# A change to a kernel

A Trainium2 kernel in Tile. Each change is traced through the code before it is run; then its result is given, and at the end why.

## The inputs

From the reference program:

~~~python
D_MODEL = 1024
BATCH = 1
SEQ = 256
DEPTH = 1
HEAD_DIM = 64
GDN_HEADS = 6
GDN_CONV = 4
GDN_CHUNK = 64
GDN_WIDTH = GDN_HEADS * HEAD_DIM
NSA_HEADS = 6
NSA_KV_HEADS = 2
NSA_GROUP = NSA_HEADS // NSA_KV_HEADS
NSA_WIDTH = NSA_HEADS * HEAD_DIM
NSA_KV_WIDTH = NSA_KV_HEADS * HEAD_DIM
CMP_LEN = 32
CMP_STRIDE = 16
CMP_HIDDEN = 256
SEL_BLOCK = 64
SEL_TOPK = 16
WINDOW = 512
Q_BLOCK = 128
FORCED_SCORE = 1e4
POOL_WINDOWS = (2, 4, 8, 16)
POOL_GROUP_DIM = 64
POOL_WIDTH = 4 * POOL_GROUP_DIM
D_MIX = GDN_WIDTH + NSA_WIDTH + POOL_WIDTH
IN_SPLITS = (3 * GDN_WIDTH, GDN_WIDTH, GDN_HEADS, GDN_HEADS, NSA_WIDTH, 6 * NSA_KV_WIDTH, 3 * NSA_HEADS, POOL_WIDTH)
D_IN = 3 * GDN_WIDTH + GDN_WIDTH + GDN_HEADS + GDN_HEADS + NSA_WIDTH + 6 * NSA_KV_WIDTH + 3 * NSA_HEADS + POOL_WIDTH
D_FF = 4 * D_MODEL
EPS = 1e-6
N_MIXERS = 4
RMS_EPS = 1e-6
N_MOD = 6
SB_HEADS = 16
SB_HEAD_DIM = D_MODEL // SB_HEADS
SB_QBLOCK = 128
GLA_HEADS = 4
GLA_DK = D_MODEL // (2 * GLA_HEADS)
def setup_inputs(seed=0):
    out = dict(first_inputs(seed))
    for name, value in second_inputs(seed + 1).items():
        if name != "x":
            out[name + "_2"] = value
    return out
def setup_inputs(seed=0):
    import zlib
    import numpy as np
    out = dict(_drawn_inputs(seed))
    spreads = {}
    factors = {'norm_mix': 3.71,
     'gdn_norm': 8.0,
     'nsa_q_norm': 8.0,
     'nsa_k_norm': 8.0,
     'cmp_pos': 4.035,
     'norm_ffn': 3.506,
     'ada_b_2': 6.147,
     'norm_g_2': 6.465,
     'final_g_2': 8.37,
     'moe_b_grp_2': 8.0,
     'moe_b_exp_2': 22.449}
    for name, (base, spread) in spreads.items():
        noise = np.random.default_rng([zlib.crc32(name.encode()), seed]).standard_normal(out[name].shape)
        drawn = base * np.exp(spread * noise) if base else spread * noise
        out[name] = __import__('jax').numpy.asarray(drawn.astype(out[name].dtype))
    for name, factor in factors.items():
        out[name] = (out[name] * factor).astype(out[name].dtype)
    return out
~~~

## The kernel

This version passes the check below. Parts that the changes do not touch are left out, as marked.

~~~python
from contextlib import ExitStack, contextmanager
import numpy as np
import concourse.bass as bass
import concourse.tile as tile
from concourse import mybir
F32 = mybir.dt.float32
F32R = mybir.dt.float32r
BF = mybir.dt.bfloat16
I32 = mybir.dt.int32
AF = mybir.ActivationFunctionType
OP = mybir.AluOpType
AX = mybir.AxisListType
PSUM = bass.MemoryType.PSUM
T = 256
# ... lines 15 to 20 left out
TILES = ((0, 0), (1, 0), (0, 1), (1, 1))
WARM = 30
EDGE = 14
# ... lines 24 to 30 stand in the diff
    [(_QKV, 512)],
    [(_QKV + 512, 512)],
    [(_QKV + 1024, 128), (_B, 6), (_A, 6), (_GT, 18), (_U, 256)],
# ... lines 34 to 37 left out
SB_CHUNKS = (("v", 0), ("qk", 0), ("qk", 1), ("qk", 2), ("v", 1), ("qk", 3))
SB_END = ((2, 0, 6), (4, 0, 7), (3, 1, 5), (3, 0, 6), (3, 0, 7), (2, 1, 6), (3, 1, 7))
W_IN_N = [sum(n for _, n in r) for r in W_IN_RANGES]
# ... lines 41 to 44 left out
def _consts():
# ... lines 46 to 62 left out
    for m in (1, 2, 4, 8, 16):
        same = (i[:, None] // (2 * m)) == (i[None, :] // (2 * m))
        lv.append(same & ((i[:, None] // m) % 2 == 0) & ((i[None, :] // m) % 2 == 1))
# ... lines 66 to 69 left out
    for g, w in enumerate((2, 4, 8, 16)):
# ... lines 71 to 89 left out
def layout(inp):
# ... lines 91 to 98 left out
    a["cmp_w1"] = np.concatenate([_blocks(g["cmp_w1"][0, k], slice(None), 8).reshape(-1) for k in range(2)])
    w = g["w_out"][0].reshape(8, 128, 1024)[[6, 7, 0, 1, 2, 3, 4, 5]].reshape(2, 4, 128, 2, 512)
    a["w_out"] = w.transpose(0, 3, 2, 1, 4).reshape(-1)
    a["w_ffn1"] = np.concatenate(
        [_blocks(g["w_ffn1"][0], slice(512 * c, 512 * c + 512), 4).reshape(-1) for c in range(8)])
# ... lines 104 to 146 left out
        self.tiles, self.n = tiles, n
    def at(self, k, cols=slice(None), m=None):
# ... lines 149 to 160 left out
class Kern:
# ... lines 162 to 164 left out
        self.side = []
# ... lines 166 to 173 left out
                return pool.tile([128, 2048], F32, name="ring")
            i -= n
    @contextmanager
    def more_ring(self, name, n):
        with self.tc.tile_pool(name=name, bufs=n, reuse_waits="tile") as pool:
# ... lines 179 to 212 left out
    def split(self, w, n, eng=None, steps=1):
        nc = self.nc
        pools = self.split_p
        pool = pools[self.nsplit % len(pools)]
        self.nsplit += 1
        hi, lo = [pool.tile([128, 1024], F32R, name=z, bufs=pools.count(pool)) for z in ("whi", "wlo")]
        eng = eng or nc.vector
        for z in range(steps):
            c = slice(n // steps * z, n // steps * (z + 1))
            nc.scalar.activation(hi[:, c], w[:, c], AF.Copy)
            eng.tensor_sub(lo[:, c], w[:, c], hi[:, c].bitcast(F32))
        return hi, lo
    def beside(self):
# ... lines 226 to 228 left out
    def after(self, *ins):
        stack = ExitStack()
        for i in ins:
            stack.enter_context(self.tc.issue_after(i.ins))
        return stack
    def table(self, name):
        self.tc.keep_in_program_order(self.nc.scalar.preload_act_table_set(name))
    def warm(self, n, tag="po"):
        p = self.ps(tag, (128, 256)) if n else None
        for _ in range(n):
            self.nc.tensor.matmul(p, self.ones[:, :128], self.ones, start=True, stop=True)
# ... lines 240 to 256 left out
    def dense(self, src, off, n, halves, lhs, outs, first=True, last=True, lead=None, eng=None):
# ... lines 258 to 260 left out
        def products(p, i):
            hi, lo = parts[p]
# ... lines 263 to 285 left out
    def dense_T(self, src, off, n, rhs, outs):
        nc = self.nc
        rh, rl = rhs
        for b in range(2):
            t = self.stream(src, off + b * 128 * 4 * n, 4 * n)
            self.beside()
            for p in range(2):
                hi, lo = self.split(t[:, p * 2 * n:(p + 1) * 2 * n], 2 * n)
# ... lines 294 to 301 left out
    def dense_out(self, src, base, lhs, outs, steps, done, first=True):
        nc = self.nc
        lh, ll = lhs
        tiles, parts, seen = {}, {}, {}
# ... lines 306 to 327 left out
    def rsqrt(self, out, in_, scale, shape, tag="rs"):
        nc = self.nc
        t = self.small.tile(shape, F32, name="rs", tag=tag)
        nc.vector.tensor_scalar(t, in_, scale, EPS, op0=OP.mult, op1=OP.add)
        nc.gpsimd.tensor_tensor(out, t, self.mhalf[:shape[0], :1].to_broadcast(shape), op=OP.pow)
    def psum(self, side, **bufs):
        if side in self.pools:
# ... lines 335 to 340 left out
    def ps(self, tag, shape=(128, 512), name=None):
        pool, n = self.tags[tag]
        return pool.tile(list(shape), F32, name=name or tag, tag=tag, bufs=n)
    def ps2(self, tag="g"):
        return [self.ps(tag) for _ in range(2)]
    def run(self):
        tc, nc, a = self.tc, self.nc, self.a
        with tc.tile_pool(name="const", bufs=1, reuse_waits="tile") as self.const, \
                tc.tile_pool(name="small", bufs=4, reuse_waits="tile") as self.small, \
                tc.tile_pool(name="split", bufs=3, reuse_waits="tile") as split, \
                tc.tile_pool(name="act", bufs=1, reuse_waits="tile") as self.act, self.more_ring("ring1", 4):
# ... lines 352 to 356 left out
            with tc.tile_pool(name="dram", bufs=1, space=bass.MemoryType.DRAM) as self.dram:
                with tc.tile_pool(name="mix", bufs=1, reuse_waits="tile") as self.mix:
                    self.mixers()
                    self.psum("left", mm=2, t=1, po=1)
# ... lines 361 to 386 left out
    def norm_T(self, g0, hi, lo):
        nc = self.nc
        def pair(k0):
            for k in (k0, k0 + 1):
                g = self.vecs[:, g0 + k:g0 + k + 1]
                nc.scalar.activation(hi.at(k), self.xT[:, k, :], AF.Copy, scale=g)
                nc.vector.scalar_tensor_tensor(lo.at(k), self.xT[:, k, :], g, hi.at(k).bitcast(F32), op0=OP.mult,
                                               op1=OP.subtract)
        return Ahead(hi, pair), lo
    def hl(self, name):
        return [Act([self.act.tile([128, 4, T], F32R, name=name + z + c, tag="h" + z + c) for c in "ab"], 4)
                for z in ("hi", "lo")]
    def tmp(self, name):
        pool, tags = self.tmp_at
        tag, bufs = tags.get(name, (name, 2))
# ... lines 402 to 423 left out
    def modulate(self, i, diag, A, B, hT):
        nc = self.nc
        tk = slice(128 * i, 128 * i + 128)
        ts = []
        for n in range(2):
            p = self.ps(("t", "po")[n], (128, 4, 128))
# ... lines 430 to 433 left out
            for k in range(4):
# ... lines 435 to 437 left out
                else:
                    nc.scalar.activation(t[:, k], p[:, k], AF.Identity, scale=A[:, kk:kk + 1], bias=B[:, kk:kk + 1])
            hi, lo = hT[0].at(4 * n, tk, 4), hT[1].at(4 * n, tk, 4)
            nc.scalar.activation(hi, t, AF.Copy)
            nc.vector.tensor_sub(lo, t, hi.bitcast(F32))
            ts.append(t)
        return ts
    def mixers(self):
        nc, a, mix, const = self.nc, self.a, self.mix, self.const
# ... lines 447 to 451 left out
        self.tmp_at = mix, {"junk": ("um", 4)}
# ... lines 453 to 468 left out
        self.qT = mix.tile([128, 3, T], F32, name="qT")
        self.kT = mix.tile([128, 2, T], F32, name="kT")
        self.rq8, self.sg = {}, {}
        for c in (3, 4):
            self.w_in_chunk(c)
# ... lines 474 to 487 stand in the diff
        nc, a, mix = self.nc, self.a, self.mix
        cst = {}
        for k, n in (("selq", 18), ("okc", 32), ("negc", 32), ("blk", 384), ("lev", 192)):
            cst[k] = mix.tile([128, n], F32, name="c_" + k)
        negf = mix.tile([128, 384], F32, name="negf", tag="um", bufs=4)
# ... lines 493 to 499 left out
        self.RB = [mix.tile([128, 2, T], F32R, name="RB" + z) for z in ("hi", "lo")]
# ... lines 501 to 513 left out
    def w_in_steps(self, c):
        nc, n = self.nc, W_IN_N[c]
        outs = [self.ps("mm")[:, :n] for _ in range(2)]
        (lh, ll), off = self.hT, self.w_off
        self.w_off += D * n
        for b in range(2):
            t = self.stream(self.a["w_in"], off + b * 128 * 4 * n, 4 * n)
            parts = [self.split(t[:, p * 2 * n:(p + 1) * 2 * n], 2 * n) for p in range(2)]
            for k in range(4 * b, 4 * b + 4):
                h, l = [z[:, k % 2 * n:(k % 2 + 1) * n] for z in parts[k // 2 % 2]]
                for i in range(2):
                    tk = slice(128 * i, 128 * i + 128)
# ... lines 526 to 532 stand in the diff
        n = W_IN_N[c]
        outs = [self.ps("mm")[:, :n] for _ in range(2)]
        if c == 0:
            with self.in_order():
                self.warm(START, "g")
# ... lines 538 to 542 left out
    def w_in_out(self, c, outs):
        nc, n = self.nc, W_IN_N[c]
        for i in range(2):
            p = self.mix.tile([128, n], F32, name=f"proj{c}{i}", tag=f"proj{c % 3 if c < 5 else 5}{i}")
            r = self.rstd0[:, i:i + 1]
            if i == 0:
                nc.scalar.activation(p, outs[i], AF.Copy, scale=r)
# ... lines 550 to 552 left out
    def conv(self, c):
        nc, mix = self.nc, self.mix
# ... lines 555 to 557 left out
        for jj in js:
            m = len(jj)
            p = self.ps("g", (128, 2, T))
            for q, j in enumerate(jj):
# ... lines 562 to 566 left out
            nc.scalar.activation(pad[:, :m, 3:], p[:, :m], AF.Copy)
            acc = mix.tile([128, 2, T], F32, name="cacc", tag="tt", bufs=4)
            for q, j in enumerate(jj):
# ... lines 570 to 578 left out
    def gdn_rows(self):
        nc, mix = self.nc, self.mix
# ... lines 581 to 587 left out
        sq = mix.tile([128, 6, T], F32, name="sq", tag="X")
# ... lines 589 to 620 left out
        RB = mix.tile([6, 2, T], F32, name="RB", tag="um", bufs=4)
# ... lines 622 to 630 left out
        nc.scalar.activation(CR[:, 2:4].rearrange("p a b -> p (a b)"), sp[:, 0], AF.Exp, scale=-1.0)
# ... lines 632 to 639 left out
        hi, lo = self.RB
        nc.scalar.activation(hi[:6], RB, AF.Copy)
        nc.vector.tensor_sub(lo[:6], RB, hi[:6].bitcast(F32))
    def gdn_main(self, fill):
        nc, mix = self.nc, self.mix
        cols = self.cols
        S9 = self.S9
        UQ = mix.tile([128, 2, 2, 6, 128], F32, name="UQ", tag="UQ")
        Y = mix.tile([128, 2, 6, 128], F32, name="YY", tag="YY")
        nc.gpsimd.memset(Y, 0.0)
        U = UQ[:, :, 1]
        work = mix.tile([128, 1536], F32, name="work", tag="X")
        Ud, Xd = [work[:, 384 * z:384 * z + 384].rearrange("p (i h c) -> p i h c", i=2, h=6) for z in range(2)]
        X = work[:64, 768:1536].rearrange("p (i h c) -> p i h c", i=2, h=6)
        nc.gpsimd.memset(X, 0.0)
        Yd = mix.tile([128, 2, 6, 32], F32, name="Yd")
        lev = self.cst["lev"].rearrange("p (a b) -> p a b", a=6)
        G = [slice(32 * g, 32 * g + 32) for g in range(4)]
        hz = [slice(3 * z, 3 * z + 3) for z in range(2)]
        heads = [[(i, h) for i in range(2) for h in hs] for hs in (range(3), range(3, 6))]
        level = lambda L: lev[:, None, None, L].to_broadcast([128, 2, 3, 32])
        def masked(L, z):
            um = mix.tile([128, 2, 3, 32], F32, name="um", tag="um", bufs=4)
            nc.gpsimd.tensor_mul(um, Ud[:, :, hz[z]], level(L))
            return um
        def blocks(z, lhsT, rhs):
            p = self.ps("g", (128, 2, 3, 32))
            for i, h in heads[z]:
                for g in G:
                    nc.tensor.matmul(p[g, i, h % 3], lhsT[g, i, h % 3], rhs[g, i, h % 3], start=True, stop=True)
            return p
        for h in range(6):
            par = slice(64 * (h % 2), 64 * (h % 2) + 64)
# ... lines 673 to 678 left out
            for i in range(2):
                tk = slice(128 * i, 128 * i + 128)
                nc.tensor.matmul(pk[:, i], S9[par, 3 + h // 2, tk], S9[par, h // 2:h // 2 + 4:3, tk],
# ... lines 682 to 686 left out
            if h % 3 == 2:
                z = h // 3
                for g in range(4):
                    o, u = Ud[G[g], :, hz[z]], U[G[g], :, hz[z], G[g]]
                    if g == 3:
                        nc.scalar.activation(o, u, AF.Copy)
                    else:
                        (nc.vector, nc.vector, nc.gpsimd)[g].tensor_copy(o, u)
                um = masked(0, z)
                for i in range(2):
                    nc.vector.tensor_sub(Yd[:, i, hz[z]], level(5)[:, i], um[:, i])
                    nc.vector.transpose(Xd[:, i, hz[z]], Yd[:, i, hz[z]])
        yield
        with self.in_order():
            for L in range(1, 5):
                um = [masked(L, z) for z in range(2)]
                tt = []
                for z in range(2):
                    p = blocks(z, um[z], Xd[:, :, hz[z]])
                    next(fill, None)
                    tt.append(mix.tile([128, 2, 3, 32], F32, name="tt", tag="tt", bufs=4))
                    nc.scalar.activation(tt[z], p, AF.Copy)
                for z in range(2):
                    p = blocks(z, Yd[:, :, hz[z]], tt[z])
                    next(fill, None)
# ... lines 712 to 758 stand in the diff
        nc.gpsimd.memset(late[:, 384:1216], 0.0)
        bc = lambda z: cols[:, z, :, None].to_broadcast([128, 6, 64])
        h6 = lambda ap: ap.rearrange("p (a b) -> p a b", a=6)
        for i in range(2):
            tk = slice(128 * i, 128 * i + 128)
            v, k = vbs[i], kxs[i]
            for j0, dst, z in ((6, v, 2 + i), (3, k, 5 - i)):
# ... lines 766 to 770 left out
                    for b in range(2):
                        nc.vector.tensor_mul(v3[:, :, 3 * b], h6(p)[:, b::2], bc(z)[:, b::2])
                else:
# ... lines 774 to 779 stand in the diff
        wT = mix.tile([128, 3, 128], F32, name="wT", tag="pad", bufs=2)
        pw = self.ps("g", (128, 3, 128))
        for h in range(6):
# ... lines 783 to 788 stand in the diff
                for h in range(6):
                    nc.tensor.matmul(pu[:, 64 * h:64 * h + 128], Y[0][:, h], vb[0][:, 64 * h:64 * h + 128],
                                     start=True, stop=True, skip_group_check=True)
            else:
                for j in range(3):
                    pj = pu[:, 128 * j:128 * j + 128]
                    nc.tensor.matmul(pj, Y[1][:, 2 * j], vb[1][:, 256 * j:256 * j + 128], start=True, stop=False)
                    nc.tensor.matmul(pj, Y[1][:, 2 * j + 1], vb[1][:, 256 * j + 128:256 * j + 256],
                                     start=False, stop=False)
                    nc.tensor.matmul(pj, wT[:, j], S_bd[:, j], start=False, stop=True)
            u = mix.tile([128, 448], F32, name=f"vn{i}")
            nc.scalar.activation(u[:, :384 + 64 * (1 - i)], pu[:, :384 + 64 * (1 - i)], AF.Copy)
# ... lines 801 to 806 stand in the diff
                                 start=True, stop=True, skip_group_check=True)
            if i == 0:
                pS = self.ps("g", (128, 3, 64))
                for h in range(6):
                    par = slice(64 * (h % 2), 64 * (h % 2) + 64)
                    nc.tensor.matmul(pS[par, h // 2], kx[0][:, 64 * h:64 * h + 64], u[:, 64 * h:64 * h + 64],
# ... lines 813 to 816 left out
            if i == 0:
                nc.vector.tensor_copy(o, h6(po[:, :384]))
            else:
                pq = self.ps("g", (128, 3, 128))
                for j in range(3):
# ... lines 822 to 828 stand in the diff
            i = nc.scalar.activation(hi, ps, AF.Copy)
            self.i_lo = nc.vector.tensor_sub(lo, ps, hi.bitcast(F32))
        else:
            i = nc.scalar.activation(hi, ps, AF.Copy, scale=scale)
            nc.vector.scalar_tensor_tensor(lo, ps, scale, hi.bitcast(F32), op0=OP.mult, op1=OP.subtract)
        return i
    def gdn_out(self, i, o):
        nc, mix = self.nc, self.mix
        z = self.proj[5, i][:, 128:512].rearrange("p (a b) -> p a b", a=6)
        th = mix.tile([128, 6, 64], F32, name="zth", tag="ee", bufs=2)
        nc.scalar.activation(th, z, AF.Tanh, scale=0.5)
# ... lines 840 to 844 left out
        nc.vector.reduce_sum(ss, sq, axis=AX.X)
# ... lines 846 to 849 left out
        of = o.rearrange("p a b -> p (a b)")
# ... lines 851 to 853 left out
        tk = slice(128 * i, 128 * i + 128)
        for z, m in ((0, 2), (2, 1)):
            self.hilo(p[:, z:z + m], self.yT[0].at(2 + z, tk, m), self.yT[1].at(2 + z, tk, m))
    def nsa_prep(self, i):
        nc, mix = self.nc, self.mix
        q, p4 = self.proj[3, i][:, 0:384], self.proj[4, i]
        k4 = p4.rearrange("p (a b) -> p a b", a=4)[:, 1::2]
        tk = slice(128 * i, 128 * i + 128)
# ... lines 862 to 865 left out
        nc.vector.reduce_sum(ss, sq, axis=AX.X)
# ... lines 867 to 874 left out
        pq = self.ps("mm", (128, 3, 128))
        for g in range(3):
            nc.tensor.transpose(pq[:, g], q[:, 128 * g:128 * g + 128], self.ident)
        nc.scalar.activation(self.qT[:, :, tk], pq, AF.Copy)
        pk = self.ps("mm", (128, 2, 128))
# ... lines 880 to 882 left out
        for b in range(2):
            nc.vector.tensor_scalar(self.kT[:, b, tk], pk[:, b], self.kg[:, b + 1:b + 2], None, op0=OP.mult)
        sg = mix.tile([128, 18], F32, name=f"sg{i}")
        nc.scalar.activation(sg, self.proj[2, i][:, 140:158], AF.Tanh, scale=0.5)
        nc.vector.tensor_scalar(sg, sg, 0.5, 0.5, op0=OP.mult, op1=OP.add)
        self.sg[i] = sg
    def compress(self):
        nc, mix, a = self.nc, self.mix, self.a
# ... lines 891 to 895 left out
        for x in range(2):
            bl = mix.tile([128, 16, 32], F32, name=f"cb{x}")
            nc.gpsimd.memset(bl[:, :, 15:32:16], 0.0)
            for hd in range(2):
                p = self.ps("mm", (128, T))
# ... lines 901 to 906 left out
                for u in range(2):
                    rows = slice(64 * u, 64 * u + 64)
# ... lines 909 to 913 left out
            B.append(bl)
            yield
        ph = self.ps("mm", (128, 256))
        for b in range(2):
            w = [self.stream(a["cmp_w1"], (2 * x + b) * 128 * 2048, 2048) for x in range(2)]
            for j in range(8):
                for x in range(2):
# ... lines 921 to 927 stand in the diff
        for j in range(2):
            nc.tensor.matmul(pt[:, j], hid[:, 128 * j:128 * j + 128], fold, start=True, stop=True)
        yield
        hT = mix.tile([128, 2, 64], F32, name="chT")
        nc.scalar.activation(hT, pt, AF.Tanh, scale=0.5)
# ... lines 933 to 938 left out
        pk = self.ps("mm", (128, 64))
# ... lines 940 to 942 left out
        nc.scalar.activation(kc, pk[:32], AF.Copy, scale=0.5)
# ... lines 944 to 952 left out
        pkt = self.ps("mm", (128, 32))
# ... lines 954 to 956 left out
        yield
        pv = self.ps("mm", (128, 64))
# ... lines 959 to 964 left out
        yield
        self.pcT = mix.tile([96, T], F32, name="pcT")
        for i in range(2):
            tk = slice(128 * i, 128 * i + 128)
            pc = self.ps("mm", (128, 96))
            for g in range(3):
                nc.tensor.matmul(pc[:, 32 * g:32 * g + 32], self.qT[:, g, tk], self.kcz, start=True, stop=True)
# ... lines 972 to 978 left out
            nc.vector.reduce_max(m, s, axis=AX.X)
            nc.vector.tensor_sub(s, s, b16(m))
            nc.scalar.activation(s, s, AF.Exp)
            nc.vector.reduce_sum(m, s, axis=AX.X)
# ... lines 983 to 987 left out
            nc.vector.tensor_mul(s, s, b16(w))
            pt = self.ps("mm", (128, 128))
# ... lines 990 to 999 stand in the diff
            par = slice(64 * kv, 64 * kv + 64)
            tk = slice(128 * i, 128 * i + 128)
            nk = 128 * (i + 1)
            rq = self.rq8[i][:, 2 * g + kv:2 * g + kv + 1]
            s = self.ps("mm", (128, 2, nk))
            nc.tensor.matmul(s, self.qT[par, g, tk], self.kT[par, :, 0:nk], start=True, stop=False)
            nc.tensor.matmul(s[:, :, nk - 128:], self.identb, self.neg[:, 2:3].to_broadcast([128, 2, 128]), start=False, stop=True)
            m = self.small.tile([128, 2], F32, name="nm")
            nc.vector.reduce_max(m, s, axis=AX.X)
# ... lines 1009 to 1012 left out
            for b in range(2):
                nc.scalar.activation(P[:, b, :nk], s[:, b], AF.Exp, scale=rq,
# ... lines 1015 to 1021 left out
        def weights_T(h, i, P):
            pt = self.ps("mm", (128, 2, i + 1, 128))
            for b in range(2):
                for k in range(i + 1):
                    nc.tensor.transpose(pt[:, b, k], P[:, b, 128 * k:128 * k + 128], self.ident)
            PT = mix.tile([128, 2, 2, 128], F32, name="PT", bufs=3)
# ... lines 1028 to 1035 stand in the diff
                    for z in range(2):
                        kv = (2 * j + z) // 3
                        nc.tensor.matmul(po[j][half(z), 128 * i:128 * i + 128], v[:, 64 * kv:64 * kv + 64],
                                         PT[z][:, b, k], start=j != 1 and i + b + k == 0, stop=False,
                                         skip_group_check=True)
        def compressed(j):
            for h in (2 * j, 2 * j + 1):
                kv, g = divmod(h, 3)
                nc.tensor.matmul(po[j][half(h)], self.vblk[:, 2 * g + kv], self.pcT, start=False, stop=True,
                                 skip_group_check=True)
# ... lines 1046 to 1064 stand in the diff
        nc, mix = self.nc, self.mix
        band = mix.tile([128, 1536], F32, name="band", tag="late")
        nc.sync.dma_start(band, self.a["c_band"])
        band = band.rearrange("p (a b) -> p a b", a=4)
        pw = mix.tile([128, 2, 128], F32, name="poolw")
        nc.sync.dma_start(pw, self.a["pool_w"].rearrange("p (a b) -> p a b", a=2))
        for gp in range(2):
            p = self.ps("mm", (128, T))
            for b in range(2):
                rows = slice(64 * b, 64 * b + 64)
                u = [self.proj[2, i][:, 158 + 64 * (2 * gp + b):158 + 64 * (2 * gp + b) + 64] for i in range(2)]
                nc.tensor.matmul(p[rows], u[0], band[:, 2 * gp + b, :T], start=True, stop=False)
                nc.tensor.matmul(p[rows, 128:], u[1], band[:, 2 * gp + b, T:], start=False, stop=True)
            d = mix.tile([128, T], F32, name="pd", tag="pd", bufs=2)
            nc.vector.tensor_copy(d, p)
            p = self.ps("mm", (128, T))
            nc.tensor.matmul(p, pw[:, gp], d, start=True, stop=True)
            self.hilo(p, self.yT[0].at(gp), self.yT[1].at(gp), self.vecs[:, V_PS + gp:V_PS + gp + 1])
    def ada_start(self):
        nc, c = self.nc, self.const
        cv = self.vecs[:, V_C:V_C + 8]
        cs = c.tile([128, 8], F32, name="cs")
        nc.scalar.activation(cs, cv, AF.Tanh, scale=0.5)
        nc.vector.scalar_tensor_tensor(cs, cs, 1.0, cv, op0=OP.add, op1=OP.mult)
# ... lines 1089 to 1094 left out
    def ada(self, q, b, pool, scratch):
        nc = self.nc
        if b == 0:
            acc = self.ada_acc[q] = pool.tile([128, D], F32, name="ada")
            nc.gpsimd.memset(acc, 0.0)
            nc.sync.dma_start(acc[0:1], self.a["ada_b"][:, D * q:D * q + D])
        acc = self.ada_acc[q]
        w = self.stream(self.a["ada_w"], (4 * q + b) * 128 * 2048, 2048)
        with self.after(self.i_ffn):
            for j in range(4):
                cc, k = slice(512 * (j % 2), 512 * (j % 2) + 512), 2 * b + j // 2
                nc.vector.scalar_tensor_tensor(acc[:, cc], w[:, 512 * j:512 * j + 512], self.cs[:, k:k + 1], acc[:, cc],
                                               op0=OP.mult, op1=OP.add)
        if b == 3:
            self.ada_end(q, scratch(), "t")
    def ada_end(self, q, modr, tag):
# ... lines 1111 to 1115 left out
        nc.scalar.activation(modr, p, AF.Copy)
# ... lines 1117 to 1125 left out
    def mod_row(self, out, q):
        d, n = self.modr[q], D // len(out)
        for z, t in enumerate(out):
            self.nc.sync.dma_start(t, bass.AP(tensor=d.tensor, offset=d.offset + n * z, ap=[[0, 128], [1, n]]))
    def ffn(self):
        nc, a = self.nc, self.a
        with self.tc.tile_pool(name="ffn", bufs=2, reuse_waits="tile") as pool:
# ... lines 1133 to 1136 left out
            acc = [self.ps2() for _ in range(2)]
            fT = {}
            def up(c):
                f = [pool.tile([128, 4, T], F32R, name="f" + z) for z in ("hi", "lo")]
                fT[c] = [Act([z], 4) for z in f]
                if c == 0:
                    outs = [self.ps("mm") for _ in range(2)]
                    self.dense(a["w_ffn1"], 0, 512, 2, hT, outs, lead=self.last_T)
                    for i in range(2):
# ... lines 1146 to 1148 left out
                        p = self.ps(("t", "po")[i], (128, 4, 128))
                        for j in range(4):
                            nc.tensor.transpose(p[:, j], r[:, 128 * j:128 * j + 128], self.ident)
                        tk = slice(128 * i, 128 * i + 128)
# ... lines 1153 to 1155 left out
                outs = [self.ps("mm", (128, 2, T)) for _ in range(2)]
                self.dense_T(a["w_ffn1"], c * D * 512, 512, hT, outs)
                for z in range(2):
                    r = pool.tile([128, 512], F32, name="relu").rearrange("p (a b) -> p a b", a=2)
                    hi, lo = [t[:, 2 * z:2 * z + 2] for t in f]
                    nc.scalar.activation(r, outs[z], AF.Relu)
                    nc.scalar.activation(r, r, AF.Square)
                    nc.scalar.activation(hi, r, AF.Copy)
                    nc.vector.tensor_sub(lo, r, hi.bitcast(F32))
# ... lines 1165 to 1181 left out
            side = [lambda q=q, b=b: self.ada(q, b, pool, scratch) for q in range(4) for b in range(4)]
            self.side = [side.pop(0) if z > 3 and (z - 4) * 16 // 27 != (z - 5) * 16 // 27 and side else None
# ... lines 1184 to 1186 left out
            with self.after(self.i_up):
# ... lines 1188 to 1206 left out
    def stick(self):
        nc, a = self.nc, self.a
        hT = self.sT
        with self.tc.tile_pool(name="sb", bufs=1, reuse_waits="tile") as pool:
            self.more_split(pool, 1)
            self.tmp_at = pool, {"junk": ("zs", 4), "hmod": ("zs", 4)}
            qT, kT = {}, {}
# ... lines 1214 to 1230 left out
            oT = [pool.tile([128, 8, T], F32R, name="o" + z, tag=tg) for z, tg in (("hi", "ohi"), ("lo", "olo"))]
            aT = {}
            def proj(c):
                kind, ix = SB_CHUNKS[c]
                off = c * D * 512
                if kind == "v":
                    outs = [self.ps("mm") for _ in range(2)]
                    if c == 0:
                        self.warm(EDGE, "z")
# ... lines 1240 to 1273 stand in the diff
                    nc.tensor.matmul(cp[:, b, 0:384], trir, hi[:, b], start=True, stop=False)
                    nc.tensor.matmul(cp[:, b, 128:256], onesm, e[:, b, 256:384], start=False, stop=False)
                    nc.tensor.matmul(cp[:, b, 0:384], trir, lo[:, b], start=False, stop=True)
                nc.vector.tensor_sub(zs, zs, cp[:, :, 0:384])
                nc.scalar.activation(zs, zs, AF.Exp)
                aT[j] = zs
            def value(j):
                po = self.ps("po", (128, T))
                for b in range(2):
                    h = 2 * j + b
                    vv = [v[h // 8][i][:, 64 * (h % 8):64 * (h % 8) + 64] for i in range(2)]
                    o = po[64 * b:64 * b + 64]
                    nc.tensor.matmul(o, vv[0], aT[j][:, b, 0:256], start=True, stop=False)
# ... lines 1287 to 1293 stand in the diff
            proj(0)
            proj(1)
            for c in range(2, 6):
                kind, ix = SB_CHUNKS[c - 1]
                if c == 5:
# ... lines 1299 to 1305 left out
                    nc.vector.reduce_sum(sw, bw.rearrange("p k n -> p n k"), axis=AX.X)
                    p = self.ps("po", (128, 36))
                    nc.tensor.matmul(p, self.one.to_broadcast([128, 128]), sw, start=True, stop=True)
                    nc.vector.tensor_add(b36, b36, p)
                for j in (2 * ix, 2 * ix + 1) if kind == "qk" else ():
                    for _ in score(j):
                        pass
# ... lines 1313 to 1317 left out
            outs, g1 = [self.ps2("mm")], []
            def scored():
                oz = self.ps("z", (128, 2, 512))
                outs.append([oz[:, 0], oz[:, 1]])
                g1.extend(pool.tile([128, 512], F32, name="g1b", tag="sk", bufs=2) for _ in range(2))
# ... lines 1323 to 1327 left out
            def x_T(n, i):
                p = self.ps(("t", "po")[n], (128, 4, 128))
# ... lines 1330 to 1342 left out
            def done(n, i):
                cc = slice(512 * n, 512 * n + 512)
                t = pool.tile([128, 512], F32, name="res", tag="sq", bufs=2)
                m = 1 if (n, i) != (1, 1) else 2
                for z in range(m):
                    c = slice(512 // m * z, 512 // m * (z + 1))
# ... lines 1349 to 1361 left out
            fill = [(n, i, k) for n in range(2) for p in range(2) for i in range(2) for k in (2 * p, 2 * p + 1)]
            fill += [(n, 0, k) for n in range(2) for k in (4, 5)] + [(n, 0, k) for n in range(2) for k in (6, 7)]
            fill += [(n, 1, k) for n in range(2) for k in range(4, 8)]
            late = {j: score(j) for j in (6, 7)}
            steps = []
            for n, f, j in SB_END:
                steps += fill[:n] + [lambda f=f, j=j: value(j) if f else next(late[j], 0)]
                fill = fill[n:]
            steps.insert(steps.index((1, 0, 0)), scored)
            steps += fill
# ... lines 1372 to 1378 left out
    def route(self, pool):
# ... lines 1380 to 1385 left out
        def first_max(v, n, name):
            m, idx, oh = sm(name + "m"), sm(name + "i"), sm(name + "o", n)
            nc.vector.reduce_max(m, v, axis=AX.X)
# ... lines 1389 to 1391 left out
            nc.vector.tensor_reduce(idx, oh, axis=AX.X, op=OP.min)
# ... lines 1393 to 1399 left out
        nc.vector.reduce_sum(gs, ge, axis=AX.X)
# ... lines 1401 to 1427 left out
        ps = self.ps("t", (128, 2, NFIX))
# ... lines 1429 to 1435 left out
        pr = self.ps("po", (128, T))
# ... lines 1437 to 1474 left out
        self.slot = c.tile([128, 4, NPOS], F32, name="slot")
        pp = self.ps("po", (128, 4, NPOS))
# ... lines 1477 to 1481 left out
    def tokens(self):
        nc = self.nc
        self.h2 = [self.moe.tile([128, 2, D], F32R, name="h2" + z) for z in ("hi", "lo")]
        for i in range(2):
            r = self.rstd3[:, i]
            for n in range(2):
                cc = slice(512 * n, 512 * n + 512)
                hi, lo = [z[:, i, cc] for z in self.h2]
# ... lines 1490 to 1506 left out
            p = self.ps("mm", (128, 2, NFIX * C))
# ... lines 1508 to 1515 left out
    def gather(self, ps, G, split=False):
# ... lines 1517 to 1530 left out
        for d in range(0, 8, m):
            p = self.ps("mm", (128, m, n))
# ... lines 1533 to 1553 left out
            if split:
                hi, lo = xg[0].at(d, cols, m), xg[1].at(d, cols, m)
# ... lines 1556 to 1592 left out
    def up(self, p, G, xg, o, e=None, beside=()):
# ... lines 1594 to 1615 left out
    def job(self, p, G, xg, o, e=None, tags=("po", "po"), last=False, split=False):
        nc, pool, C, W = self.nc, self.mpool, 128 // G, 512 // G
        if split:
            pg = self.ps2("pg")
            for k in range(4):
                w = self.moe_w(p, k, e)
                for q in range(2):
                    hi, lo = self.split(w[q], 1024)
# ... lines 1624 to 1639 left out
        pt = self.ps("mm", (128, nb, 128))
        for b in range(nb):
            nc.tensor.transpose(pt[:, b], s[:, 128 * b:128 * b + 128], self.ident)
        py = self.ps2("py")
        if split:
            hT = [pool.tile([128, 4, 128], F32R, name="ht" + z) for z in ("hi", "lo")]
            self.hilo(pt, hT[0], hT[1])
            for n in range(2):
                w = self.moe_w(p, 4 + n, e)
                for h in range(2):
                    hi, lo = self.split(w[h], 1024)
# ... lines 1651 to 1672 left out
        po = self.ps("mm", (128, T))
# ... lines 1674 to 1682 left out
        def scale(n):
# ... lines 1684 to 1705 left out
            ps = [[self.ps("po"), self.ps("mm")], self.ps2("pg")]
# ... lines 1707 to 1719 left out
    def experts(self):
        with self.tc.tile_pool(name="moe", bufs=1, reuse_waits="tile") as self.moe, self.tc.tile_pool(name="jobs", bufs=1, reuse_waits="tile") as self.xpool:
            self.experts_begin()
            with self.tc.tile_pool(name="job", bufs=1, reuse_waits="tile") as self.mpool:
                self.positions()
    def experts_begin(self):
# ... lines 1726 to 1729 left out
        with self.tc.tile_pool(name="route", bufs=1, reuse_waits="tile") as pool:
# ... lines 1731 to 1770 left out
    def walk(self, order, batches, tags, split=False):
        nc, done = self.nc, {}
        where = {p: (ps, G, 128 // G * z) for ps, G in batches for z, p in enumerate(ps)}
        for z, p in enumerate(order):
# ... lines 1775 to 1777 left out
            ps, G, o = where[p]
# ... lines 1779 to 1820 left out
        outs = [self.ps2() for _ in range(2)]
# ... lines 1822 to 1857 left out
~~~

## The check

Each version is built for the chip and then run in the instruction-level simulator with its race detector on. The run must end, and the outputs must be finite and agree with the reference within bounds. A version can fail by a data race, a semaphore race, a deadlock, NaN or inf, wrong values, a read of memory that it has not written, or a refusal by the build. The simulator fills memory that was never written with NaN and refuses most reads of bytes that still belong to an earlier tile. Tile gives a tile its slot at its first write; tiles of one tag take their slots in the order in which the code first writes them, while other ready work may be reordered; a deadlock over slots is found when the kernel is built.

## Change 1, to the kernel above

~~~diff
--- before.py
+++ after.py
@@ -24,7 +24,7 @@
 START = 22
 MIX = (4, 3, 5)
 KEEP = (6, 3)
-LEAD = 1
+BESIDE = "ww ww wwc ww wwc ww wwn ww n c n c n n c n c n n c n n c n"
 LOW = 200
 _QKV, _Z, _B, _A, _Q, _KV, _GT, _U = 0, 1152, 1536, 1542, 1548, 1932, 2700, 2718
 W_IN_RANGES = [
@@ -474,14 +474,20 @@
         self.yT = self.hl("y")
         self.pool_mixer()
         self.gdn_rows()
-        beside = self.compress()
-        gdn = self.gdn_main(self.w_in_steps(5))
+        side = {"w": self.w_in_steps(5), "c": self.compress(), "n": self.nsa()}
+        fill = ([next(side[z], None) for z in part] for part in BESIDE.split())
+        gdn = self.gdn_main(fill)
         next(gdn)
         for i in range(2):
             self.nsa_prep(i)
-        next(gdn)
-        next(gdn, None)
-        self.nsa(beside)
+        i_last = next(gdn)
+        with self.after(i_last):
+            for _ in gdn:
+                for z in "cnn":
+                    next(side[z], None)
+            for z in "cn":
+                for _ in side[z]:
+                    pass
         self.x = self.act.tile([128, 2, D], F32, name="x", tag="x")
         nc.scalar.dma_start(self.x, a["x"].rearrange("p (k t) -> p k t", k=2))
     def mixer_consts(self):
@@ -526,7 +532,8 @@
                     nc.tensor.matmul(outs[i], lh.at(k, tk), h, start=k == 0, stop=False)
                     nc.tensor.matmul(outs[i], lh.at(k, tk), l, start=False, stop=False)
                     nc.tensor.matmul(outs[i], ll.at(k, tk), h, start=False, stop=k == 7)
-                    yield
+                    if (k, i) != (7, 1):
+                        yield
         self.w_in_out(c, outs)
     def w_in_chunk(self, c):
         nc = self.nc
@@ -712,47 +719,47 @@
                     nc.vector.tensor_sub(Xd[:, :, hz[z]], Xd[:, :, hz[z]], p)
                     for i in range(2):
                         nc.vector.transpose(Yd[:, i, hz[z]], Xd[:, i, hz[z]])
-        for _ in fill:
-            pass
-        for g in range(4):
-            nc.gpsimd.tensor_copy(Y[G[g], :, :, G[g]], Yd[G[g]])
-        for g in range(2):
-            nc.scalar.activation(X[G[g], :, :, G[g]], Xd[G[g]], AF.Copy)
-        V = mix.tile([128, 2, 6, 32], F32, name="V5", tag="um", bufs=4)
-        for z in range(2):
-            p = self.ps("g", (128, 2, 3, 32))
-            for i, h in heads[z]:
-                for g in (0, 2):
-                    nc.tensor.matmul(p[G[g + 1], i, h % 3], U[G[g], i, h, G[g + 1]], Xd[G[g], i, h],
-                                     start=True, stop=True)
-            self.warm(MIX[0], "g")
-            nc.vector.tensor_scalar(V[G[1], :, hz[z]], p[G[1]], -1.0, None, op0=OP.mult)
-            nc.scalar.activation(V[G[3], :, hz[z]], p[G[3]], AF.Copy, scale=-1.0)
-        for z in range(2):
-            p = self.ps("g", (128, 2, 3, 32))
-            for i, h in heads[z]:
-                nc.tensor.matmul(p[G[1], i, h % 3], Yd[G[1], i, h], V[G[1], i, h], start=True, stop=True)
-                for g in (0, 2):
-                    nc.tensor.matmul(p[G[g], i, h % 3], V[G[g + 1], i, h], Yd[G[g + 1], i, h],
-                                     start=True, stop=True)
-            self.warm(MIX[1], "g")
-            nc.vector.tensor_copy(X[G[1], :, hz[z], G[0]], p[G[1]])
-            nc.scalar.activation(Y[G[2], :, hz[z], G[3]], p[G[2]], AF.Copy)
-            nc.vector.tensor_copy(Y[G[0], :, hz[z], G[1]], p[G[0]])
-        V = [mix.tile([128, 2, 3, 64], F32, name="V6", tag="um", bufs=4) for _ in range(2)]
-        for z in range(2):
-            p = self.ps("g", (128, 2, 3, 64))
-            for i, h in heads[z]:
-                nc.tensor.matmul(p[64:, i, h % 3], U[:64, i, h, 64:], X[:, i, h], start=True, stop=True)
-            self.warm(MIX[2], "g")
-            nc.scalar.activation(V[z][64:], p[64:], AF.Copy, scale=-1.0)
-        for z in range(2):
-            p = self.ps("g", (128, 2, 3, 64))
-            for i, h in heads[z]:
-                nc.tensor.matmul(p[:64, i, h % 3], V[z][64:, i, h % 3], Y[64:, i, h, 64:], start=True, stop=True)
-            nc.vector.tensor_copy(Y[:64, :, hz[z], 64:], p[:64])
+            for g in range(4):
+                nc.gpsimd.tensor_copy(Y[G[g], :, :, G[g]], Yd[G[g]])
+            for g in range(2):
+                nc.scalar.activation(X[G[g], :, :, G[g]], Xd[G[g]], AF.Copy)
+            V = mix.tile([128, 2, 6, 32], F32, name="V5", tag="um", bufs=4)
+            for z in range(2):
+                p = self.ps("g", (128, 2, 3, 32))
+                for i, h in heads[z]:
+                    for g in (0, 2):
+                        nc.tensor.matmul(p[G[g + 1], i, h % 3], U[G[g], i, h, G[g + 1]], Xd[G[g], i, h],
+                                         start=True, stop=True)
+                next(fill, None)
+                nc.vector.tensor_scalar(V[G[1], :, hz[z]], p[G[1]], -1.0, None, op0=OP.mult)
+                nc.scalar.activation(V[G[3], :, hz[z]], p[G[3]], AF.Copy, scale=-1.0)
+            for z in range(2):
+                p = self.ps("g", (128, 2, 3, 32))
+                for i, h in heads[z]:
+                    nc.tensor.matmul(p[G[1], i, h % 3], Yd[G[1], i, h], V[G[1], i, h], start=True, stop=True)
+                    for g in (0, 2):
+                        nc.tensor.matmul(p[G[g], i, h % 3], V[G[g + 1], i, h], Yd[G[g + 1], i, h],
+                                         start=True, stop=True)
+                next(fill, None)
+                nc.vector.tensor_copy(X[G[1], :, hz[z], G[0]], p[G[1]])
+                nc.scalar.activation(Y[G[2], :, hz[z], G[3]], p[G[2]], AF.Copy)
+                nc.vector.tensor_copy(Y[G[0], :, hz[z], G[1]], p[G[0]])
+            V = [mix.tile([128, 2, 3, 64], F32, name="V6", tag="um", bufs=4) for _ in range(2)]
+            for z in range(2):
+                p = self.ps("g", (128, 2, 3, 64))
+                for i, h in heads[z]:
+                    nc.tensor.matmul(p[64:, i, h % 3], U[:64, i, h, 64:], X[:, i, h], start=True, stop=True)
+                next(fill, None)
+                nc.scalar.activation(V[z][64:], p[64:], AF.Copy, scale=-1.0)
+            for z in range(2):
+                p = self.ps("g", (128, 2, 3, 64))
+                for i, h in heads[z]:
+                    i_last = nc.tensor.matmul(p[:64, i, h % 3], V[z][64:, i, h % 3], Y[64:, i, h, 64:],
+                                              start=True, stop=True)
+                next(fill, None)
+                nc.vector.tensor_copy(Y[:64, :, hz[z], 64:], p[:64])
         Y = [Y[:, i] for i in range(2)]
-        yield
+        yield i_last
         vb, kx = [], []
         late = mix.tile([128, 1984], F32, name="late", tag="late")
         vbs, kxs = (late[:, :448], late[:, 448:1216]), (late[:, 1216:1600], late[:, 1600:])
@@ -774,6 +781,7 @@
                     nc.vector.tensor_mul(h6(dst[:, :384]), h6(p), bc(z))
             vb.append(v)
             kx.append(k)
+            yield
         vn = []
         S_bd = mix.tile([128, 3, 128], F32, name="S_bd", tag="pad", bufs=2)
         nc.gpsimd.memset(S_bd, 0.0)
@@ -783,6 +791,7 @@
             nc.tensor.matmul(pw[64 * (h % 2):64 * (h % 2) + 64, h // 2], kx[1][:, 64 * h:64 * h + 64], Y[1][:, h],
                              start=True, stop=True)
         nc.scalar.activation(wT, pw, AF.Copy, scale=-1.0)
+        yield
         for i in range(2):
             pu = self.ps("g", (128, 448))
             if i == 0:
@@ -801,6 +810,7 @@
             if i == 1:
                 nc.gpsimd.memset(u[:, 384:], 0.0)
             vn.append(u)
+            yield
             po = self.ps("g", (128, 448))
             for h in range(6):
                 nc.tensor.matmul(po[:, 64 * h:64 * h + 128], UQ[:, i, 0, h], u[:, 64 * h:64 * h + 128],
@@ -822,7 +832,9 @@
                     nc.tensor.matmul(pq[:, j], S9[:, j, 128:], S_bd[:, j], start=True, stop=True)
                 nc.vector.tensor_mul(o, pq.rearrange("p a (b c) -> p (a b) c", b=2), bc(6))
                 nc.vector.tensor_add(o, o, h6(po[:, :384]))
+            yield
             self.gdn_out(i, o)
+            yield
     def hilo(self, ps, hi, lo, scale=None):
         nc = self.nc
         if scale is None:
@@ -921,7 +933,8 @@
                     g = 64 * (j % 2) + 32 * x
                     nc.tensor.matmul(ph[g:g + 32], B[x][:, 8 * b + j], w[x][:, 256 * j:256 * j + 256],
                                      start=b == 0 and j < 2, stop=b == 1 and j > 5)
-            yield
+                if j % 4 == 3:
+                    yield
         hid = mix.tile([128, 256], F32, name="chid", tag="pd", bufs=2)
         nc.scalar.activation(hid, ph, AF.Copy)
         pt = self.ps("mm", (128, 2, 64))
@@ -990,10 +1003,9 @@
             nc.tensor.transpose(pt[:96], s.rearrange("p a b -> p (a b)"), self.ident)
             nc.vector.tensor_copy(self.pcT[:, tk], pt[:96])
             yield
-    def nsa(self, beside):
+    def nsa(self):
         nc, mix = self.nc, self.mix
-        pa = self.ps("mm", (128, 2, T), name="po")
-        po = [pa[:, 0], pa[:, 1], None]
+        po = []
         half = lambda h: slice(64 * (h % 2), 64 * (h % 2) + 64)
         def score(h, i):
             kv, g = divmod(h, 3)
@@ -1028,8 +1040,11 @@
             nc.scalar.activation(PT[:, :, :i + 1], pt, AF.Copy)
             return PT
         def values(j, i, PT):
+            if not po:
+                pa = self.ps("mm", (128, 2, T), name="po")
+                po.extend([pa[:, 0], pa[:, 1]])
             if j == 2 and i == 0:
-                po[2] = self.ps("mm", (128, T), name="po")
+                po.append(self.ps("mm", (128, T), name="po"))
             for b in range(2):
                 for k in range(i + 1):
                     v = self.proj[4, k][:, 256:384] if b == 0 else self.proj[5, k][:, 0:128]
@@ -1046,19 +1061,16 @@
             self.hilo(po[j], self.yT[0].at(5 + j), self.yT[1].at(5 + j))
         steps = [(2 * j + z, i) for j in range(3) for i in range(2) for z in range(2)]
         P, PT = {}, {}
-        for _ in range(LEAD):
-            next(beside, None)
         for n in range(len(steps) + 1):
-            next(beside, None)
             if n < len(steps):
                 P[steps[n]] = score(*steps[n])
+                yield
             if n:
                 h, i = steps[n - 1]
                 PT[h % 2] = weights_T(h, i, P[h, i])
                 if h % 2:
                     values(h // 2, i, PT)
-        for _ in beside:
-            pass
+                yield
         for j in range(3):
             compressed(j)
     def pool_mixer(self):
@@ -1240,34 +1252,38 @@
                     self.dense(a["sb_w_in"], off, 512, 2, hT, outs, lead=self.last_T if c == 0 else None)
                     if c == 0:
                         self.ordered.close()
-                    for i in range(2):
-                        nc.vector.tensor_copy(v[ix][i], outs[i])
+                    nc.scalar.activation(v[ix][0], outs[0], AF.Copy)
+                    self.i_proj = nc.vector.tensor_copy(v[ix][1], outs[1])
                     return
                 outs = [self.ps("mm", (128, 2, T)) for _ in range(2)]
                 self.dense_T(a["sb_w_in"], off, 512, hT, outs)
                 qT[ix], kT[ix] = [pool.tile([128, 2, T], F32, name=z, bufs=2) for z in ("sq", "sk")]
-                nc.scalar.activation(qT[ix], outs[0], AF.Copy)
+                nc.scalar.activation(qT[ix], outs[0], AF.Copy, scale=0.125)
                 self.i_proj = nc.vector.tensor_copy(kT[ix], outs[1])
             def score(j):
                 z = self.ps("z", (128, 2, 512))
+                q, k = [[t[j // 2][64 * b:64 * b + 64, j % 2] for b in range(2)] for t in (qT, kT)]
                 for b in range(2):
-                    par = slice(64 * b, 64 * b + 64)
-                    q, k = qT[j // 2][par, j % 2], kT[j // 2][par, j % 2]
-                    nc.tensor.matmul(z[:, b, 0:256], k[:, 0:128], q, start=True, stop=False)
-                    nc.tensor.matmul(z[:, b, 256:384], k[:, 128:256], q[:, 128:256], start=False, stop=False)
+                    nc.tensor.matmul(z[:, b, 0:256], k[b][:, 0:128], q[b], start=True, stop=False)
+                for b in range(2):
+                    nc.tensor.matmul(z[:, b, 256:384], k[b][:, 128:256], q[b][:, 128:256], start=False, stop=False)
+                for b in range(2):
                     zz = z[:, b].rearrange("p (a b) -> p a b", a=4)
                     nc.tensor.matmul(zz[:, 0:3:2], self.identb, self.neg[:, 1:2].to_broadcast([128, 2, 128]), start=False, stop=True)
                 z = z[:, :, 0:384]
                 zs = pool.tile([128, 2, 384], F32, name="zs", tag="zs", bufs=4)
-                nc.vector.tensor_scalar(zs, z, 0.125, None, op0=OP.mult)
                 e = pool.tile([128, 2, 384], F32, name="ze", bufs=2)
-                nc.scalar.activation(e, z, AF.Abs, scale=0.125)
+                nc.scalar.activation(e, z, AF.Abs)
+                if j < 6:
+                    nc.scalar.activation(zs, z, AF.Copy)
+                else:
+                    nc.vector.tensor_copy(zs, z)
                 nc.scalar.activation(e, e, AF.Exp, scale=-1.0)
                 nc.scalar.activation(e, e, AF.Ln, bias=self.one)
                 nc.vector.scalar_tensor_tensor(e, zs, 0.0, e, op0=OP.max, op1=OP.add)
                 hi, lo = [pool.tile([128, 2, 384], F32R, name="ze" + x) for x in ("hi", "lo")]
                 nc.scalar.activation(hi, e, AF.Copy)
-                (nc.gpsimd if j < 6 else nc.vector).tensor_sub(lo, e, hi.bitcast(F32))
+                nc.vector.tensor_sub(lo, e, hi.bitcast(F32))
                 yield
                 cp = self.ps("c", (128, 2, 512))
                 for b in range(2):
@@ -1287,7 +1303,9 @@
                     nc.tensor.matmul(o[:, 128:256], vv[1], aT[j][:, b, 256:384], start=False, stop=True)
                 self.hilo(po, oT[0][:, j], oT[1][:, j])
             scratch = lambda: pool.tile([128, 2, 384], F32, name="ze", bufs=2).rearrange("p a b -> p (a b)")[:, 0:256]
-            self.side = [None] * 4 + [lambda q=q, b=b: ada(q, b) for q in (4, 5) for b in range(4)]
+            side = {z: (4, b) for b, z in enumerate((2, 4, 6, 8))}
+            side.update({z: (5, b) for b, z in enumerate((9, 10, 11, 13))})
+            self.side = [(lambda q=side[z][0], b=side[z][1]: ada(q, b)) if z in side else None for z in range(14)]
             def ada(q, b):
                 with self.after(self.i_proj):
                     self.ada(q, b, pool, scratch)
~~~

### Trace

1. The diff, hunk by hunk.
- `LEAD` goes; `BESIDE` comes.
- `mixers`: `w_in_steps(5)`, `compress()` and `nsa()` become side generators that `fill` draws on. The rest of `gdn` runs under `self.after(i_last)`.
- `w_in_steps`: no yield after (7, 1).
- `gdn_main`: the block after the levels moves inside `in_order`, `warm` calls become `next(fill, None)`, later yields are added. Tags g, um, X, YY.
- `compress`: a yield after every four j. PSUM tile `ph`, tag mm.
- `nsa`: a generator with lazy `po`. Tag mm.
- `proj`, `score`: v copy on ScalarE, 0.125 moved into q, matmul order, engines for `zs` and `lo`. Tags z, zs, ze.
- `self.side` in `stick`: 14 entries.

2. Does the string run `w` to its end before `proj[5, i]` is read? `w_in_steps` visits 16 (k, i) pairs and yields at 15, so the 16th `next` reaches `w_in_out`. The first eight parts of `BESIDE` hold two w each, 16 in all. Part 8 is taken at the end of L=2, since each level makes four `next(fill, None)` calls. The first n (part 7) is `score(0, 0)`, which reads `qT`, `kT`, `rq8`; `nsa_prep` precedes `next(gdn)`. The first `values` is n call 5, after part 8. Order holds.

3. Count of fill calls: 4 levels times 4, plus 8, is 24. The parts number 8 + 15 = 23. The 24th returns None by its default. Consumed: n ten times, c eight times.

4. Can `compressed` run before `self.pcT` exists? The n generator yields once for n=0, twice for each n from 1 to 11, once for n=12: 24. Call 25 runs `compressed`. The remaining gdn yields are 2 (`kx.append`), 1 (`wT`), and 3 per i: 9. Each trip adds one c and two n. After trip 7 n stands at 24, so call 25 falls in trip 8. Visible compress yields: 2 for x, 4 for `ph`, one after `pt`, one after `pkt`, one after `pv`, 2 for pcT, 11 in all. With c at 8, the twelfth call, which ends it, is in trip 4. Thus pcT and `vblk` come before their readers, with four trips to spare even if a hidden line yields once or twice more.

5. Slots of mm, the prime deadlock suspicion. The bufs count for mixers is left out. The earlier kernel held `pa` and `po[2]` together while the last score took another bank, so at least three existed. New holds: `outs` takes two through part 8. Meanwhile c calls 1 and 2 use `p`, read out within the same call as far as printed, and n call 1 uses `s`, read by `nc.scalar.activation(P...` in that call. Peak three. Next, `ph` from c call 3 to call 7, and `pa` from n call 5: plus one transient `s` or `pt`, three. In c call 7 `hid` reads `ph` before `pt` is written; compress's `pt` spans to call 8, with `pa` and the n call's own tile: three. `po[2]` is written at n call 21, trip 6, after c has ended in trip 4. With program order inside `in_order`, every release therefore precedes the write that wants it.

6. Tag g: each `p` in the moved block is read before its successor needs more than was needed before; `next(fill)` lies between matmul and copy, yet fill uses mm only in the printed lines. Tag um: V5 alone, then two V6 tiles out of four. Tags of nsa's `P` and compress's `s` are left out; a shared tag with gdn cannot be ruled on. `zth` (tag ee, two) sits outside `in_order`, where it can be delayed while other work proceeds.

7. Ring order: w_in chunk 5 issues its two streams at w calls 1 and 9; cmp_w1 streams begin at c call 3, after part 8. The stream order is as before, and only the two `w` tiles stay across the added yields.

8. PSUM bits of lazy `po`. `pa` is one 2 KiB bank. For j=0, i=b=k=0 sets start on both halves z, clearing all four quadrants (the Trainium skill, PSUM: `first_mm` clears the bank on the quadrants written). j=1 then never starts and overwrites clear columns. The `values` order j=0 then j=1 is kept. `ph` starts with j<2, x<2, one per quadrant; a yield in the middle brings only other banks.

9. `i_last`: bound in the last z loop and yielded after the block. `self.after` wants `.ins`, which other callers use on builder results. Everything behind the edge on TensorE is later in program order, so the edge by itself closes no cycle of dependencies.

10. `score`. z is [128, 2, 512] fp32, one bank per b. Starts for b=0 and b=1 clear separate banks; columns 256:384 follow without start and overwrite; the identity matmul adds on blocks 0 and 2. The two row tiles (partitions 0-63 and 64-127) write different banks, so the row-tile collision the Trainium skill warns of under PSUM does not arise. Scale: q carries 0.125, an exact power of two, so Abs and Copy drop theirs. The mask is no longer divided by eight; it becomes more negative, Exp still goes to 0 and the softplus term stays 0. The value in `neg[:, 1]` is left out.

11. `e` is now first written before `zs`. Tag ze has two slots, for j from 2 to 5 freed by cp matmuls of score j-2, which need no zs of j; zs has four, for j = 4 and 5 freed by `value(j-4)`; `scratch` takes slots of ze too, and junk and hmod tiles take slots of zs. No hold-and-wait loop. ScalarE and VectorE both read z for j≥6; Tile orders same-bank pairs. `lo` on VectorE reads SBUF operands, legal.

12. Side list. Entry 2 is drawn during `proj(1)` if `dense` calls `beside` twice; `ada` then needs `self.i_proj`, which `proj(0)` now sets through its `nc.vector.tensor_copy(v[ix][1]...`. Had it not, the attribute would be missing. Entries 12 and 13 lie beyond six chunks of two; `ada(5, 3)` then depends on `dense_out` calling `beside`, and those lines are left out. The accumulator "ada" is passed from q=4 (entry 8) to q=5 (entry 9) in order.

13. Weighing: no printed line leads to a fault. Open points are the hidden tags of `P` and `s` (D) and the draw of entry 13 (a build error). The riskiest new access is `values` reading `proj[5, k]` beside the running gdn; the sixteenth w in part 8 closes it. The forecast is a pass.

Verdict before the run: it passes the check (chance of passing: 77 in 100).

### Result

The version deadlocked.

~~~text
DeadlockException: Deadlock detected!
Tile x_2142 (needed by I-2143, InstDMACopy from kernel.py::492) is waiting for a slot of tag 'x' (without tag= or offset=, a tile's tag is its name) of pool 'act' (bufs=1); all of that tag's slots are held by S9_250.
Tile yhia_667 (needed by I-684, InstActivation from kernel.py::844) is waiting for a slot of tag 'hhia' of pool 'act' (bufs=1); all of that tag's slots are held by hhia_113.
Tile um_1409 (needed by I-1410, InstTensorTensor from kernel.py::670) is waiting for a slot of tag 'um' (without tag= or offset=, a tile's tag is its name) of pool 'mix' (bufs=4); all of that tag's slots are held by um_1065, um_1067, um_1253, um_1255.
Tile mm_1010 (needed by I-1011, InstMatmult from kernel.py::916) is waiting for a slot of tag 'mm' (without tag= or offset=, a tile's tag is its name) of pool 'psumleft' (bufs=4); all of that tag's slots are held by mm_682, mm_693, mm_920, mm_921.
Tile ring_2156 (needed by I-2157, InstDMACopy from kernel.py::187) is waiting for a slot of tag 'ring' (without tag= or offset=, a tile's tag is its name) of pool 'ring1' (bufs=4); all of that tag's slots are held by ring_1326, ring_1328, ring_1518, ring_1520.
If the tiles on a line above must be live at the same time, raise bufs= for their tag or give some of them another tag.
  line 1872, in kernel: with tile.TileContext(nc, schedule_with_timeline_sim=True) as tc:
~~~

## Trying a fix

All four mm slots are taken when `compress` wants mm_1010. From the numbering, mm_682 and mm_693 are the second `p` of each `pool_mixer` round; the `hilo` activation I-684 (line 844) cannot write yhia_667 while hhia_113, the input `hT` of `w_in_steps(5)`, is live. mm_920 and mm_921 are that generator's `outs`. Part 3 of `BESIDE`, `wwc`, draws `compress` after six of sixteen w calls, inside `in_order`, so the remaining w calls that release `hT` and `outs` stand behind mm_1010. The um, x and ring lines likely follow. The n of part 7 has the same slip through `s`. Every w must precede the first c or n. The string sets that order; more mm slots would cost PSUM whose total is not printed.

~~~diff
--- before.py
+++ after.py
@@ -25,5 +25,5 @@
 MIX = (4, 3, 5)
 KEEP = (6, 3)
-BESIDE = "ww ww wwc ww wwc ww wwn ww n c n c n n c n c n n c n n c n"
+BESIDE = "ww ww ww ww ww ww ww ww cn c cn c n n c n c n n c n n c nn"
 LOW = 200
 _QKV, _Z, _B, _A, _Q, _KV, _GT, _U = 0, 1152, 1536, 1542, 1548, 1932, 2700, 2718
~~~

The sixteen w calls now use only their own two mm tiles, so `hT` ends, `yT` gets its slots and the pool tiles leave before `compress` writes. The draws of c and n moved behind them keep their totals, so later trips keep their counts. After part 8, `ph`, `pa` and one transient tile need three of four mm slots. Hidden tags of `P` and `s`, and the changed `stick` code that this deadlock kept from running, remain the risk. Chance of passing: 77 in 100.

The patched version passed the check.

The run confirms that `BESIDE` carried the deadlock; nothing was run on a chip. The patch cures the fault but adds more order than needed. "Every w must precede the first c or n" is too strong: `hhia_113` holds k = 0 to 3, which eight draws finish. So "The n of part 7 has the same slip" is false, after fourteen draws. Given up: c and n between `w` draws. That only the first c needed moving was not run.

## Why change 1 failed

The rule comes from the message (`bufs=4`, `bufs=1`) and the code's order: a slot is free only after its tile's last use, and when all of a tag's slots are held, at least one holder's last use, with everything it waits for, must not be held behind the write that wants a slot. The body of `in_order` is not printed. Previously the fill held only `w`, and `beside` began after it drained: two pool tiles plus two `outs` sufficed.

On a chip. The build stops while the instructions are being ordered, so no program exists and nothing reaches a chip.

The trace in hindsight. Step 5 went wrong. It counted "Peak three" and closed with "every release therefore precedes the write that wants it", having counted only tiles opened inside the fill. The earlier `self.pool_mixer()` was never visited, nor `hl`, which gives every name the same tags, `tag="h" + z + c`, in a pool with `bufs=1`. Its floor of "at least three" was true but low: pool mixer plus `outs` already needed four.

Step 3 miscounted. The tail of `BESIDE` has 16 parts, so there are 24 parts for 24 calls, and n is drawn eleven times. Hence in step 4 call 25 falls in trip 7, and in step 5 `po[2]` comes in trip 5; `pcT` is still early enough.

Step 12's doubt about entry 13 stands in lines the patch leaves alone, and the patched version passed. Step 13 named D only through hidden tags of `P` and `s`; its "no printed line leads to a fault" falls with step 5, since `pool_mixer`, `hilo` and `hl` are printed, though the line that makes `self.hT` and the slot count of mm are left out and come from the message.

To carry over. When work that takes PSUM slots is interleaved into an in-order stretch, count also the tiles opened before it whose last reader waits for work that the stretch has yet to do. Here the evacuation waited for the slot of an operand that the stretch still read.
